# A change to a kernel

A Trainium2 kernel in Tile. Each change is traced through the code before it is run; then its result is given, and at the end why.

## The inputs

From the reference program:

~~~python
D_MODEL = 1024
BATCH = 1
SEQ = 512
DEPTH = 2
F32 = jnp.float32
PLE_DIM = 256
EPS = 1e-6
NEG = -1e30
TINY = 1e-30
SSD_W = D_MODEL
SSD_HEAD_DIM = 64
SSD_H = SSD_W // SSD_HEAD_DIM
SSD_G = 2
SSD_HG = SSD_H // SSD_G
SSD_N = 128
SSD_CONV = 5
SSD_XBC = SSD_W + 2 * SSD_G * SSD_N
SSD_CHUNK = 64
HG_W = D_MODEL
HG_HEAD_DIM = 128
HG_H = HG_W // HG_HEAD_DIM
HG_CHUNK = 16
ML_W = D_MODEL
ML_HEAD_DIM = 128
ML_H = ML_W // ML_HEAD_DIM
ML_CHUNK = 64
N_BRANCH = 3
D_FF = 2816
FFN_CONV = 3
IN_SIZES = (SSD_W, SSD_XBC, 2 * SSD_H,
            HG_W, 2 * HG_W, HG_W, HG_W,
            ML_W, ML_W, ML_W, 2 * ML_H, 2 * ML_H, ML_W,
            N_BRANCH * D_MODEL)
N_IN = sum(IN_SIZES)
kernel_name = 'bidir_hybrid_ssd_hgrn2_mlstm_block'
~~~

The reference program's inputs, by name, type and shape:

~~~text
x: float32 [1, 512, 1024]
p: float32 [2, 1, 512, 256]
norm_mix_g: float32 [2, 1024]
w_in: float32 [2, 1024, 14912]
ssd_conv_w: float32 [2, 5, 1536]
ssd_conv_b: float32 [2, 1536]
ssd_dt_bias: float32 [2, 2, 16]
ssd_a_log: float32 [2, 2, 16]
ssd_d: float32 [2, 16]
ssd_norm_g: float32 [2, 1024]
hg_lb_raw: float32 [2, 2, 1024]
hg_norm_g: float32 [2, 1024]
ml_i_bias: float32 [2, 2, 8]
ml_f_bias: float32 [2, 2, 8]
ml_norm_g: float32 [2, 1024]
w_br_ssd: float32 [2, 1024, 1024]
w_br_hg: float32 [2, 1024, 1024]
w_br_ml: float32 [2, 1024, 1024]
w_out: float32 [2, 1024, 1024]
norm_ffn_g: float32 [2, 1024]
w_up: float32 [2, 1024, 5632]
ffn_conv_w: float32 [2, 3, 5632]
ffn_conv_b: float32 [2, 5632]
w_down: float32 [2, 2816, 1024]
w_ple: float32 [2, 256, 1024]
w_ple_gate: float32 [2, 1024, 1024]
final_norm_g: float32 [1024]
~~~

## The kernel

This version passes the check below. Parts that the changes do not touch are left out, as marked.

~~~python
import concourse.bass as bass
import concourse.tile as tile
from concourse import mybir
F32 = mybir.dt.float32
F32R = mybir.dt.float32r
AF = mybir.ActivationFunctionType
ALU = mybir.AluOpType
PSUM = bass.MemoryType.PSUM
ENGS = (mybir.EngineType.PE, mybir.EngineType.Activation, mybir.EngineType.DVE)
DRAM = bass.MemoryType.DRAM
D, S, L, DFF, EPS, NEG, TINY = 1024, 512, 2, 2816, 1e-6, -1e30, 1e-30
C = 128
WPRI = 100
NPRI = 120
XPRI = 100
DTMIN = 1e-20
ORDER = "a a a a a z z a b S z z b b b b b g z z 0 0 0 z 0 z 0 1 g 1 g 1 1 g g 1 g 0 g g 0 1"
NF = DFF // 128
Z0, XBC0, DT0, GQ0, GF0, GI0, GG0 = 0, 1024, 2560, 2592, 3616, 5664, 6688
MQ0, MK0, MV0, MI0, MF0, MO0, GA0 = 7712, 8736, 9760, 10784, 10800, 10816, 11840
FPART = ((0, 8), (8, 15), (15, 22))
def _unit_plan():
    r = lambda a, n: list(range(a, a + n))
    k8 = list(range(8))
    u = [("s0", "w_in", k8, r(DT0, 32) + r(MI0, 16) + r(MF0, 16))]
    def win(name, c0):
        u.append((name, "w_in", k8, r(c0, 128)))
    for g in range(2):
        for i in range(4):
            win(f"xs{4 * g + i}", XBC0 + 512 * g + 128 * i)
        win(f"sB{g}", XBC0 + 1024 + 128 * g)
        win(f"sC{g}", XBC0 + 1280 + 128 * g)
        for i in range(4):
            win(f"z{4 * g + i}", Z0 + 512 * g + 128 * i)
    def wtok(name, c0):
        for i in range(2):
            u.append((f"{name}{i}", "w_in", list(range(4 * i, 4 * i + 4)), r(c0, 256)))
    for h in range(8):
        if h % 2 == 0:
            wtok(f"gv{h}", GI0 + 128 * h)
        for n, c0 in (("gq", GQ0), ("gf0", GF0), ("gf1", GF0 + 1024), ("gg", GG0)):
            win(f"{n}_{h}", c0 + 128 * h)
    for h in range(8):
        if h % 2 == 0:
            wtok(f"mv{h}", MV0 + 128 * h)
        for n, c0 in (("mq", MQ0), ("mk", MK0), ("mo", MO0)):
            win(f"{n}_{h}", c0 + 128 * h)
    for b, wn in enumerate(("w_br_ssd", "w_br_hg", "w_br_ml")):
        for i in range(8):
            win(f"ga{b}{i}", GA0 + 1024 * b + 128 * i)
            u.append((f"br{b}{i}", wn, k8, r(128 * i, 128)))
    for i in range(8):
        u.append((f"wo{i}", "w_out", k8, r(128 * i, 128)))
    for j in range(NF):
        u.append((f"ua{j}", "w_up", k8, r(128 * j, 128)))
        u.append((f"uv{j}", "w_up", k8, r(DFF + 128 * j, 128)))
    for n, (a, b) in enumerate(FPART):
        for i in range(8):
            u.append((f"dn{n}{i}", "w_down", list(range(a, b)), r(128 * i, 128)))
    for i in range(8):
        u.append((f"pg{i}", "w_ple_gate", k8, r(128 * i, 128)))
    for i in range(2):
        u.append((f"pl{i}", "w_ple", [0, 1], r(512 * i, 512)))
    return u
PLAN = _unit_plan()
FIRST = ("s0", "xs0", "xs1")
UOFF = {}
# ... lines 68 to 71 left out
ULAYER = _o
_PC = [("mix", 8), ("cw", 60), ("cb", 12), ("sng", 8), ("hng", 8), ("mng", 8), ("ffg", 8),
       ("fw", 132), ("fb", 44), ("lb", 32), ("fin", 8)]
PCOL = {}
# ... lines 76 to 79 left out
NPC = _o
ROW = {"dtb": (0, 32), "alog": (32, 32), "ib": (64, 16), "fb": (80, 16), "sd": (96, 16)}
NROW = 112
CON = {"ident": (0, 128), "trif": (128, 128), "trib": (256, 128), "mnf": (384, 128), "mnb": (512, 128),
       "elast": (640, 128), "efirst": (768, 128), "hgm": (896, 448)}
NCON = 1344
def fap(t, off, dims):
    return bass.AP(t.tensor, t.offset + off, [t.ap[0]] + dims)
class Body:
    def __init__(self, tc, xT, pT, wf, par, rows, con, out):
        self.tc, self.nc = tc, tc.nc
        self.xT, self.pT, self.wf, self.par, self.rows, self.con, self.out = xT, pT, wf, par, rows, con, out
    def t2(self, name, cols=512, dt=F32):
        return self.sp.tile([128, cols], dt, name=name, tag="t2", padded_shape=[128, 512])
    def tx(self, name, cols=512, tag="xd"):
        return self.xp[tag].tile([128, cols], F32, name=name, tag=tag, padded_shape=[128, 512])
    def t4(self, name, cols=1024):
        return self.sp4.tile([128, cols], F32, name=name, tag="t4", padded_shape=[128, 1032])
    def big(self, name, dt=F32):
        return self.sp.tile([128, S], dt, name=name, tag="t2", padded_shape=[128, 512])
    def bank(self, name):
        return self.ps.tile([128, 512], F32, name=name, tag="sc")
    def pbank(self, name):
        return self.pp.tile([128, 512], F32, name=name, tag="pj")
    def pc(self, name, i):
        return self.part[:, PCOL[name][0] + i:PCOL[name][0] + i + 1]
    def c(self, name):
        o, n = CON[name]
        return self.cont[:, o:o + n]
    def mm(self, *a, **k):
        return self.nc.tensor.matmul(*a, **k)
    def transposes(self, src, ps=None):
        ps = self.bank("tp") if ps is None else ps
        for i, x in enumerate(src):
            self.nc.tensor.transpose(ps[:, i * C:i * C + C], x, self.c("ident"))
        return ps
    def weights(self, name, l=None):
        with self.tc.high_priority(offset=WPRI):
            return self.weights_split(self.weights_load(name, l))
    def weights_load(self, name, l=None):
        off, nk, ncol = UOFF[name]
        n = nk * ncol
        off += (self.l if l is None else l) * ULAYER
        raw = self.wp.tile([128, n], F32, name="wraw", tag="wraw", padded_shape=[128, 1024])
        self.nc.sync.dma_start(raw, self.wf[off:off + 128 * n].rearrange("(p n) -> p n", p=128))
        return raw, nk
    def weights_split(self, raw):
        raw, nk = raw
        n = raw.shape[1]
        hi = self.wp.tile([128, n], F32R, name="whi", tag="whi", padded_shape=[128, 1024])
        lo = self.wp.tile([128, n], F32R, name="wlo", tag="wlo", padded_shape=[128, 1024])
        self.split(raw, hi, lo)
        v = lambda t: t.rearrange("p (k c) -> p k c", k=nk)
        return v(hi), v(lo)
    def proj(self, w, xh, xl, name, c0=0):
        wh, wl = self.weights(w) if isinstance(w, str) else w
        nk = wh.shape[1]
        ps = self.pbank(name)
        for k in range(nk):
            a, b = wh[:, k, c0:c0 + 128], wl[:, k, c0:c0 + 128]
            self.mm(ps, a, xh[k], start=k == 0, stop=False)
            self.mm(ps, a, xl[k], start=False, stop=False)
            self.mm(ps, b, xh[k], start=False, stop=k == nk - 1)
        return ps
    def uproj(self, w):
        return self.proj(w, self.uh, self.ul, w)
    def split(self, src, hi, lo, scale=None):
        nc = self.nc
        if scale is None:
            nc.scalar.copy(hi, src)
            nc.vector.tensor_tensor(lo, src, hi.bitcast(F32), op=ALU.subtract)
        else:
            nc.scalar.activation(hi, src, AF.Copy, scale=scale)
            nc.vector.scalar_tensor_tensor(lo, src, scale, hi.bitcast(F32), op0=ALU.mult, op1=ALU.subtract)
    def ssq(self, n, add=None, temp=None, whole=False):
        return dict(ps=self.bank("ssq"), n=n, i=0, acc=None, add=add or self.nc.gpsimd,
                    whole=whole, temp=temp or (lambda name: self.tx(name, tag="sq")))
    def ssq_add(self, q, x):
        nc = self.nc
# ... lines 159 to 165 left out
            q["add"].tensor_tensor(q["acc"], q["acc"], sq, op=ALU.add)
        if last:
            self.mm(q["ps"][:, 0:4], self.ones, self.zero4, start=True, stop=False)
            self.ssq_cols(q["ps"], q["acc"], q["whole"])
            if not q["whole"]:
                self.ssq_cols(q["ps"], sq, True)
    def ssq_cols(self, ps, sq, last):
        for t in range(4):
            self.mm(ps[:, t:t + 1], sq[:, t * C:t * C + C], self.ones1, start=False, stop=last and t == 3)
    def ssq_rows(self, q, scale, eps):
        return self.ssq_bcast(self.rstd(q["ps"][:, 0:4], scale, eps))
    def ssq_bcast(self, r):
        rb = self.bank("rb")
        for t in range(4):
            self.bcast_rows(rb[:, t * C:t * C + C], r[:, t:t + 1])
        return rb
    def rstd(self, ss, scale, eps):
        ms = self.sm.tile([128, 4], F32, name="ms", tag="ms")
        self.nc.vector.tensor_scalar(ms, ss, scale, eps, op0=ALU.mult, op1=ALU.add)
        r = self.sm.tile([128, 4], F32, name="rs", tag="rs")
        self.nc.gpsimd.tensor_tensor(r, ms, self.mhalf.to_broadcast([128, 4]), op=ALU.pow)
        return r
    def bcast_rows(self, ps, col):
        self.mm(ps, col.to_broadcast([128, 128]), self.c("ident"), start=True, stop=True)
    def norm_apply(self, h, rb, g):
        with self.tc.high_priority(offset=NPRI):
            self.norm_split(h, rb, g)
    def norm_split(self, h, rb, g):
        nc = self.nc
        self.uh = [self.up.tile([128, S], F32R, name="uh", tag=f"uh{i}") for i in range(8)]
        self.ul = [self.up.tile([128, S], F32R, name="ul", tag=f"ul{i}") for i in range(8)]
        for i in range(8):
            u = self.t2("u")
            nc.vector.scalar_tensor_tensor(u, h[i], self.pc(g, i), rb, op0=ALU.mult, op1=ALU.mult)
            self.split(u, self.uh[i], self.ul[i])
    def scalars_ssd(self):
        nc, sm = self.nc, self.lsm
# ... lines 203 to 205 left out
        for t in range(4):
            nc.tensor.transpose(p4[:, t, :], raw[:, t * C:t * C + C], self.c("ident")[0:64, 0:64])
        rw = lambda n: self.rowt[:, ROW[n][0]:ROW[n][0] + ROW[n][1]].unsqueeze(1).to_broadcast([128, 4, ROW[n][1]])
        x = sm.tile([128, 4, 48], F32, name="spx")
        ii = sm.tile([128, 4, 16], F32, name="ii")
        nc.vector.tensor_tensor(x[:, :, 0:32], p4[:, :, 0:32], rw("dtb"), op=ALU.add)
        nc.vector.tensor_tensor(ii, p4[:, :, 32:48], rw("ib"), op=ALU.add)
        nc.vector.scalar_tensor_tensor(x[:, :, 32:48], p4[:, :, 48:64], -1.0, rw("fb"),
                                       op0=ALU.mult, op1=ALU.subtract)
        fl = lambda t: t.rearrange("p a b -> p (a b)")
        xf = fl(x)
        e = sm.tile([128, 192], F32, name="spe")
        nc.vector.scalar_tensor_tensor(e, xf, -1.0, xf, op0=ALU.mult, op1=ALU.min)
        nc.scalar.activation(e, e, AF.Exp)
        r = sm.tile([128, 192], F32, name="spr")
        nc.vector.tensor_scalar_add(r, e, 2.0)
        nc.vector.reciprocal(r, r)
        nc.vector.tensor_tensor(r, r, e, op=ALU.mult)
        q = sm.tile([128, 192], F32, name="spq")
        nc.vector.tensor_tensor(q, r, r, op=ALU.mult)
        nc.vector.tensor_scalar_mul(e, q, 2.0 / 17)
        for n in (15, 13, 11, 9, 7, 5, 3):
            nc.vector.scalar_tensor_tensor(e, e, 2.0 / n, q, op0=ALU.add, op1=ALU.mult)
        nc.vector.scalar_tensor_tensor(e, e, 2.0, r, op0=ALU.add, op1=ALU.mult)
        sp = sm.tile([128, 4, 48], F32, name="sp")
        nc.vector.scalar_tensor_tensor(fl(sp), xf, 0.0, e, op0=ALU.max, op1=ALU.add)
        self.dt = sp[:, :, 0:32]
        a = sm.tile([128, 32], F32, name="acoef")
        nc.scalar.activation(a, self.rowt[:, ROW["alog"][0]:ROW["alog"][0] + 32], AF.Exp)
        la = sm.tile([128, 4, 48], F32, name="la")
        nc.vector.scalar_tensor_tensor(la[:, :, 0:32], self.dt, -1.0,
                                       a.unsqueeze(1).to_broadcast([128, 4, 32]),
                                       op0=ALU.mult, op1=ALU.mult)
        nc.vector.tensor_scalar_mul(la[:, :, 32:48], sp[:, :, 32:48], -1.0)
        self.la = la
        ps = self.bank("cum")
        cf = ps[:, 0:192].rearrange("p (t c) -> p t c", t=4)
        cb = ps[:, 192:384].rearrange("p (t c) -> p t c", t=4)
        self.mm(ps[:, 0:192], self.c("trif"), fl(la), start=True, stop=True)
        self.mm(ps[:, 192:384], self.c("trib"), fl(la), start=True, stop=True)
        ac = sm.tile([128, 4, 48], F32, name="ac")
        for lo, n in ((0, 16), (32, 8)):
            nc.vector.tensor_copy(ac[:, :, lo:lo + n], cf[:, :, lo:lo + n])
            nc.vector.tensor_copy(ac[:, :, lo + n:lo + 2 * n], cb[:, :, lo + n:lo + 2 * n])
        self.ac = ac
        self.nac = sm.tile([128, 4, 16], F32, name="nac")
        nc.vector.tensor_scalar_mul(self.nac, ac[:, :, 16:32], -1.0)
        self.dac = sm.tile([128, 4, 16], F32, name="dac")
        nc.vector.tensor_tensor(self.dac, ac[:, :, 16:32], ac[:, :, 0:16], op=ALU.subtract)
        self.dtf = sm.tile([128, 4, 16], F32, name="dtf")
        nc.vector.tensor_scalar_max(self.dtf, self.dt[:, :, 0:16], DTMIN)
        self.dtq = sm.tile([128, 4, 16], F32, name="dtq")
        nc.vector.reciprocal(self.dtq, self.dtf)
        nc.vector.tensor_tensor(self.dtq, self.dtq, self.dt[:, :, 16:32], op=ALU.mult)
        ps = self.bank("acr")
        for t in range(4):
            nc.tensor.transpose(ps[0:32, t * C:t * C + C], ac[:, t, 0:32], self.c("ident"))
        acr = self.t2("acr")[0:32, :]
        nc.vector.tensor_copy(acr, ps[0:32, :])
        nc.sync.dma_start(self.acd, acr)
        ps = self.bank("tot")
        self.mm(ps[:, 0:192], self.ones, fl(la), start=True, stop=True)
        tot = sm.tile([128, 4, 48], F32, name="tot")
        nc.vector.tensor_copy(fl(tot), ps[:, 0:192])
        ea = sm.tile([128, 4, 32], F32, name="ea")
        nc.scalar.activation(ea, ac[:, :, 0:32], AF.Exp)
        for lo in (8, 24):
            nc.vector.tensor_scalar_mul(ea[:, :, lo:lo + 8], ea[:, :, lo:lo + 8], 0.5)
        dec = sm.tile([128, 4, 32], F32, name="dec")
        nc.scalar.activation(dec, tot[:, :, 0:32], AF.Exp)
        we = sm.tile([128, 4, 32], F32, name="we")
        nc.vector.tensor_tensor(we, tot[:, :, 0:32], ac[:, :, 0:32], op=ALU.subtract)
        nc.scalar.activation(we, we, AF.Exp)
        nc.vector.tensor_tensor(we, we, self.dt, op=ALU.mult)
        self.ea, self.dec, self.we = ea, dec, we
        self.tot, self.ii = tot, ii
    def scalars_ml(self):
        nc, sm, la, ac, ii = self.nc, self.lsm, self.la, self.ac, self.ii
        fl = lambda t: t.rearrange("p a b -> p (a b)")
        b16 = ac[:, :, 32:48]
        lf = la[:, :, 32:48]
        mcol = self.bank("mcol")
        for d in range(2):
            rows = []
            for src in (lf, ii):
                pr = self.bank("rowp")
                for t in range(4):
                    nc.tensor.transpose(pr[0:8, t * C:t * C + C], src[:, t, 8 * d:8 * d + 8], self.c("ident"))
                rt = self.t2("mrow")
                nc.vector.tensor_copy(rt[0:8, :], pr[0:8, :])
                rows.append(rt[0:8, :])
            m = self.t2("mrows")[0:8, :]
            if d == 0:
                nc.vector.tensor_tensor_scan(m, rows[0], rows[1], NEG, op0=ALU.add, op1=ALU.max)
            else:
                nc.vector.tensor_tensor_scan(m[:, ::-1], rows[0][:, ::-1], rows[1][:, ::-1], NEG,
                                             op0=ALU.add, op1=ALU.max)
            for t in range(4):
                nc.tensor.transpose(mcol[:, 16 * t + 8 * d:16 * t + 8 * d + 8], m[:, t * C:t * C + C],
                                    self.c("ident")[0:8, 0:8])
        mc = sm.tile([128, 4, 16], F32, name="mc")
        nc.vector.tensor_copy(fl(mc), mcol[:, 0:64])
        ps = self.bank("mend")
        self.mm(ps[:, 0:64], self.c("elast"), fl(mc), start=True, stop=True)
        self.mm(ps[:, 64:128], self.c("efirst"), fl(mc), start=True, stop=True)
        me = sm.tile([128, 6, 16], F32, name="me")
        nc.vector.memset(me, 0.0)
# ... lines 313 to 315 left out
        g = sm.tile([128, 4, 16], F32, name="mg")
        nc.vector.tensor_tensor(g, ii, b16, op=ALU.subtract)
        rt = sm.tile([128, 4, 16], F32, name="mrt")
        nc.vector.tensor_tensor(rt, b16, mc, op=ALU.subtract)
        self.mg = g
        ps = self.bank("mrr")
# ... lines 322 to 326 left out
        wi = sm.tile([128, 4, 16], F32, name="wi")
        mp = sm.tile([128, 4, 16], F32, name="mp")
# ... lines 329 to 331 left out
        nc.vector.tensor_scalar_min(wi, wi, 0.0)
        nc.scalar.activation(wi, wi, AF.Exp)
        wk = sm.tile([128, 4, 16], F32, name="wk")
        mt = self.tot[:, :, 32:48]
        nc.vector.tensor_tensor(wk, g, mt, op=ALU.add)
        nc.vector.tensor_tensor(wk, wk, me[:, 1:5, :], op=ALU.subtract)
        nc.vector.tensor_scalar_min(wk, wk, 0.0)
        nc.scalar.activation(wk, wk, AF.Exp)
        md = sm.tile([128, 4, 16], F32, name="md")
        nc.vector.tensor_tensor(md, mp, mt, op=ALU.add)
        nc.vector.tensor_tensor(md, md, me[:, 1:5, :], op=ALU.subtract)
        nc.vector.tensor_scalar_min(md, md, 0.0)
        nc.scalar.activation(md, md, AF.Exp)
        em = sm.tile([128, 4, 16], F32, name="em")
        nc.vector.tensor_scalar(em, mc, -1.0, 88.0, op0=ALU.mult, op1=ALU.min)
        nc.scalar.activation(em, em, AF.Exp)
        self.wi, self.wk, self.md, self.em = wi, wk, md, em
    def conv_silu(self, ps, i, dst, twice):
        nc = self.nc
        acc = self.t2("cacc")
        w = lambda j: self.pc("cw", 5 * i + j)
        nc.scalar.activation(acc, ps, AF.Identity, bias=self.pc("cb", i), scale=w(2))
        for j in (0, 1, 3, 4):
            o = j - 2
            a, b = max(0, -o), min(S, S - o)
            nc.vector.scalar_tensor_tensor(acc[:, a:b], ps[:, a + o:b + o], w(j), acc[:, a:b],
                                           op0=ALU.mult, op1=ALU.add)
        self.silu(dst, acc, twice)
    def silu(self, dst, x, twice):
        if twice:
            self.nc.scalar.activation(dst, x, AF.Tanh, scale=0.5)
            self.nc.vector.scalar_tensor_tensor(dst, dst, 1.0, x, op0=ALU.add, op1=ALU.mult)
        else:
            self.nc.scalar.activation(dst, x, AF.Silu)
    def first_banks(self):
        return [self.pbank("s0")[0:64, :], self.pbank("xs0"), self.pbank("xs1")]
    def first_proj(self, ps, w, k, xh, xl):
        for p, (wh, wl) in zip(ps, w):
            self.mm(p, wh[:, k, :], xh, start=k == 0, stop=False)
            self.mm(p, wh[:, k, :], xl, start=False, stop=False)
            self.mm(p, wl[:, k, :], xh, start=False, stop=k == 7)
    def begin(self, cp):
        nc, tc = self.nc, self.tc
        with tc.manual_schedule(engines={mybir.EngineType.SP}), tc.high_priority(offset=10000):
            g0 = self.t2("g0", 8)
            o = PCOL["mix"][0]
            nc.sync.dma_start(g0, self.par[0, :, o:o + 8])
            raw = [self.weights_load(FIRST[0])]
            for i in range(8):
                self.h.append(self.big("h"))
                nc.sync.dma_start(self.h[i], self.xT[i * C:i * C + C, :])
            raw += [self.weights_load(n) for n in FIRST[1:]]
            self.layer_params()
        x = [(self.big("xh", F32R), self.big("xl", F32R)) for _ in range(8)]
        w, ps = [], self.first_banks()
        with tc.manual_schedule(engines=set(ENGS)), tc.high_priority(offset=10000):
            self.setup(cp)
            ssq = self.ssq(8, nc.vector, lambda n: self.tx(n, tag="xd"), whole=True)
            first = lambda k, n: self.first_proj(ps[n:n + 1], w[n:n + 1], k, *x[k])
            w.append(self.weights_split(raw[0]))
            for i in range(8):
                self.split(self.h[i], *x[i], scale=g0[:, i:i + 1])
                first(i, 0)
                self.ssq_add(ssq, self.h[i])
            w.append(self.weights_split(raw[1]))
            for i in range(2):
                first(i, 1)
            rb = self.ssq_rows(ssq, 1.0 / D, EPS)
            w.append(self.weights_split(raw[2]))
            for i in range(2, 8):
                first(i, 1)
            for i in range(8):
                first(i, 2)
        with tc.high_priority(offset=XPRI):
            self.s0r, rs = self.t2("s0r")[0:64, :], self.t2("rs")
            out = [self.s0r, self.tx("xsr", tag="ti"), self.tx("xsr", tag="ti")]
            nc.scalar.copy(rs, rb)
            for n in range(3):
                nc.vector.tensor_tensor(out[n], rs[0:64, :] if n == 0 else rs, ps[n], op=ALU.mult)
        nc.sync.dma_start(self.cont[:, C:], self.con[:, C:])
        return out[1:], rb
    def ssd_proj(self, g, xt, bc, first=()):
        nc = self.nc
        k = 0.5 if g else 1.0
        xt += [self.t2("xt") for _ in range(4)]
        for i in range(4):
            ps = first[i] if i < len(first) else self.uproj(f"xs{4 * g + i}")
            xc = self.t2("xc")
            self.conv_silu(ps, 4 * g + i, xc, g)
            tp = self.transposes([xc[:, t * C:t * C + C] for t in range(4)])
            for t in range(4):
                nc.scalar.activation(xt[t][:, i * C:i * C + C], tp[:, t * C:t * C + C], AF.Copy, scale=k)
            yield
        bc += [self.t2("bch"), self.t2("cch"), self.t2("bt")]
# ... lines 426 to 430 left out
    def ssd_gate(self, i, sz):
        sz.append(self.t2("sz"))
        self.silu(sz[-1], self.uproj(f"z{i}"), i >= 4)
    def ssd_scan(self, g, xt, bc, vs, yh, yl):
        nc = self.nc
        bch, cch, bt = bc
        hs = lambda a, c, d: a[:, c, 16 * d + 8 * g:16 * d + 8 * g + 8]
        h8 = lambda a, c, d: hs(a, c, d).unsqueeze(2).to_broadcast([128, 8, 64])
        v8 = lambda t: t.rearrange("p (h c) -> p h c", h=8)
        def state_next(c, d, prev):
            xw = self.tx("xw", tag="xw")
            nc.gpsimd.tensor_tensor(v8(xw), v8(xt[c]), h8(self.we, c, d), op=ALU.mult)
            ps = self.bank("sps")
            self.mm(ps, bt[:, c * C:c * C + C], xw, start=True, stop=True)
            dst = self.t2("sst")
            if prev is None:
                nc.scalar.copy(dst, ps)
            else:
                nc.vector.tensor_tensor(v8(dst), v8(prev), h8(self.dec, c, d), op=ALU.mult)
                nc.vector.tensor_tensor(dst, dst, ps, op=ALU.add)
            return dst
        sb = [None] * 4
        for c in (3, 2, 1):
            sb[c - 1] = state_next(c, 1, sb[c])
        yield
        sf = None
        dsk = self.rowt[:, ROW["sd"][0] + 8 * g:ROW["sd"][0] + 8 * g + 8].unsqueeze(2).to_broadcast([128, 8, 64])
        for c in range(4):
            cs = slice(c * C, c * C + C)
            pcb = self.bank("pcb")
            self.mm(pcb[:, 0:C], bch[:, cs], cch[:, cs], start=True, stop=True)
            cbm = []
            for tri in ("trif", "trib"):
                t = self.sm.tile([128, 128], F32, name="cb", tag=f"cb{tri}")
                nc.vector.scalar_tensor_tensor(t, pcb[:, 0:C], 0.25 if g else 1.0, self.c(tri),
                                               op0=ALU.mult, op1=ALU.mult)
                cbm.append(t)
            rows = []
            for d in range(2):
                e = self.t4("att").rearrange("p (h l) -> p h l", h=8)
                nc.sync.dma_start(e, self.acd[16 * d + 8 * g:16 * d + 8 * g + 8, cs].partition_broadcast(128))
                rows.append(e)
            xs, xd = self.tx("xsk"), self.tx("xdt")
            nc.gpsimd.tensor_tensor(v8(xd), v8(xt[c]), hs(self.dtf, c, 0).unsqueeze(2).to_broadcast([128, 8, 64]),
                                    op=ALU.mult)
            nc.gpsimd.tensor_tensor(v8(xs), v8(xt[c]), dsk, op=ALU.mult)
            for h in range(8):
                hd = 8 * g + h
                nc.vector.scalar_tensor_tensor(rows[0][:, h, :], rows[0][:, h, :], self.dac[:, c, hd:hd + 1],
                                               rows[1][:, h, :], op0=ALU.add, op1=ALU.min)
                nc.scalar.activation(rows[0][:, h, :], rows[0][:, h, :], AF.Exp, bias=self.nac[:, c, hd:hd + 1])
            att = rows[1]
            for h in range(8):
                nc.vector.scalar_tensor_tensor(att[:, h, :], cbm[1], self.dtq[:, c, 8 * g + h:8 * g + h + 1], cbm[0],
                                               op0=ALU.mult, op1=ALU.add)
            nc.vector.tensor_tensor(att, att, rows[0], op=ALU.mult)
            py = self.bank("py")
            for h in range(8):
                self.mm(py[:, h * 64:h * 64 + 64], att[:, h, :], xd[:, h * 64:h * 64 + 64], start=True, stop=True)
            new = state_next(c, 0, sf) if c < 3 else None
            y = xt[c]
            nc.vector.tensor_tensor(y, xs, py, op=ALU.add)
            for d, st in ((0, sf), (1, sb[c])):
                if st is None:
                    continue
                pi = self.bank("pint")
                self.mm(pi, cch[:, cs], st, start=True, stop=True)
                tmp = self.tx("ssi", tag="ti")
                nc.vector.tensor_tensor(v8(tmp), v8(pi), h8(self.ea, c, d), op=ALU.mult)
                nc.gpsimd.tensor_tensor(y, y, tmp, op=ALU.add)
            sf = new
            yield
        ssq = self.ssq(4, whole=True)
        for i in range(4):
            tp = self.transposes([xt[c][:, i * C:i * C + C] for c in range(4)])
            nc.vector.tensor_tensor(vs[i], vs[i], tp, op=ALU.mult)
            self.ssq_add(ssq, vs[i])
        yield
        rb = self.ssq_rows(ssq, 1.0 / 512, 4 * EPS if g else EPS)
        for i in range(4):
            nc.vector.scalar_tensor_tensor(vs[i], vs[i], self.pc("sng", 4 * g + i), rb, op0=ALU.mult, op1=ALU.mult)
            self.split(vs[i], yh[4 * g + i], yl[4 * g + i])
        yield
    def values(self, w, v):
        ws = [self.weights(f"{w}0"), self.weights(f"{w}1")]
        for t in range(4):
            ps = self.pbank(w)
            for k in range(8):
                a, b = self.uh[k][:, t * C:t * C + C], self.ul[k][:, t * C:t * C + C]
                wh, wl = (x[:, k % 4, :] for x in ws[k // 4])
                self.mm(ps[:, 0:256], a, wh, start=k == 0, stop=False)
                self.mm(ps[:, 0:256], a, wl, start=False, stop=False)
                self.mm(ps[:, 0:256], b, wh, start=False, stop=k == 7)
            self.nc.scalar.copy(v[:, t, :, 0:128], ps[:, 0:256].rearrange("p (h c) -> p h c", h=2))
    def hg_proj(self, h):
# ... lines 526 to 530 left out
        F = self.t4("hF").rearrange("p (d t) -> p d t", d=2)
        K = self.t4("hK").rearrange("p (d t) -> p d t", d=2)
# ... lines 533 to 551 left out
    def hg_scan(self, h, q, F, K, v, gs, yh, yl):
        nc = self.nc
        Q = self.t4("hQ").rearrange("p (d t) -> p d t", d=2)
        kk = self.t2("hkk")
        for d in range(2):
            nc.vector.tensor_tensor(Q[:, 1 - d, :], q, F[:, d, :], op=ALU.mult)
        nc.gpsimd.tensor_tensor(kk, K[:, 0, :], K[:, 1, :], op=ALU.add)
        blk = self.t2("hblk")
        at = self.t2("hat")
        at3 = at.rearrange("p (c t) -> p c t", c=4)
        def products(ps, slot, m, kc=None):
            for c in range(4):
                o = (c % 2) * 256 + slot * 64
                for b in range(2):
# ... lines 566 to 568 left out
                    if m == 0:
                        self.mm(out, kk[:, t0:t0 + 64], q[:, t0:t0 + 64], start=True, stop=True, tile_position=pos)
                    elif m == 64:
                        t1 = c * C + 64 * (1 - b)
                        self.mm(out, K[:, b, t0:t0 + 64], Q[:, 1 - b, t1:t1 + 64], start=True, stop=True,
                                tile_position=pos)
                    else:
                        self.mm(out, kc[:, t0:t0 + 64], fap(Q, t0, [[2 * m, 32 // m], [512 + m, 2], [1, m]]),
                                start=True, stop=True, tile_position=pos)
        def mix(t, m):
            return fap(t, 0, [[2 * m, 256 // m], [512 + m, 2], [1, m]])
        def masked(ps, lvl, n, dst):
            for j in range(2):
                mk = self.tx("hmk", 128 * n, "ti")
                v = lambda t: t.rearrange("p (c l) -> p c l", c=2)
                nc.vector.tensor_tensor(v(mk), v(ps[j])[:, :, 0:64 * n],
                                        self.c("hgm")[:, 64 * lvl:64 * (lvl + n)].unsqueeze(1).to_broadcast([128, 2, 64 * n]),
                                        op=ALU.mult)
                nc.vector.tensor_reduce(dst[:, 128 * j:128 * j + 128].rearrange("p (c t) -> p c t", c=2),
                                        mk.rearrange("p (c l t) -> p c t l", c=2, l=n),
                                        axis=mybir.AxisListType.X, op=ALU.add)
        low = [self.bank("hlow") for _ in range(2)]
        products(low, 0, 0)
        for lvl in range(1, 8):
# ... lines 593 to 598 left out
            if m < 64:
                kc = self.tx("hkc")
                nc.scalar.copy(kc.rearrange("p (n a j) -> p n a j", a=2, j=m), kv)
            products(low, lvl % 4, m, kc)
# ... lines 603 to 615 left out
        for d in range(2):
            order = (0, 1, 2) if d == 0 else (3, 2, 1)
            kp = self.transposes([K[:, d, c * C:c * C + C] for c in order])
            kt = self.tx("hkt", 384, "xw")
            nc.scalar.copy(kt, kp[:, 0:384])
            ps = self.bank("hsp")
            for j, c in enumerate(order):
                self.mm(ps[:, j * C:j * C + C], kt[:, j * C:j * C + C], v[:, c, :], start=True, stop=True)
            stt = self.t2("hst", 384)
            nc.scalar.copy(stt[:, 0:C], ps[:, 0:C])
# ... lines 626 to 632 left out
        for c in range(4):
            cs = slice(c * C, c * C + C)
            terms = [(at3[:, c, :], v[:, c, :])]
            if st[0][c] is not None:
                terms.append((Q[:, 1, cs], st[0][c]))
            if st[1][c] is not None:
                terms.append((Q[:, 0, cs], st[1][c]))
            for j, (a, x) in enumerate(terms):
                self.mm(po[:, cs], a, x, start=j == 0, stop=j == len(terms) - 1)
        ss = self.sm.tile([128, 4], F32, name="hss", tag="hss")
# ... lines 643 to 670 left out
    def ml_scan(self, h, q, k, v, so, yh, yl):
        nc = self.nc
        qk = self.bank("mqk")
        for c in range(4):
            cs = slice(c * C, c * C + C)
            self.mm(qk[:, cs], k[:, cs], q[:, cs], start=True, stop=True)
        e = self.t4("me", 1024).rearrange("p (d t) -> p d t", d=2)
        for d in range(2):
            nc.sync.dma_start(e[:, d, :], self.rtd[8 * d + h].partition_broadcast(128))
            mn = self.c("mnf") if d == 0 else self.c("mnb")
            for c in range(4):
                cs = slice(c * C, c * C + C)
                nc.vector.scalar_tensor_tensor(e[:, d, cs], e[:, d, cs], self.mg[:, c, 8 * d + h:8 * d + h + 1], mn,
                                               op0=ALU.add, op1=ALU.add)
        nc.scalar.activation(e, e, AF.Exp)
        nc.vector.tensor_tensor(e, e, qk.unsqueeze(1).to_broadcast([128, 2, 512]), op=ALU.mult)
        kt = self.t2("mkts")
        nc.scalar.copy(kt, self.transposes([k[:, c * C:c * C + C] for c in range(4)]))
# ... lines 689 to 691 left out
        for d in range(2):
            c = 0 if d == 0 else 3
            self.mm(edge[:, d * 129:d * 129 + 129], e[:, d, c * C:c * C + C], v[:, c, :], start=True, stop=True)
        nc.scalar.copy(n[:, 0, 0, :], edge[:, 0:129])
        nc.scalar.copy(n[:, 1, 3, :], edge[:, 129:258])
        for d in range(2):
            hd = 8 * d + h
            o = orders[d]
            wv = self.tx("mwv", 387, "xd").rearrange("p (c n) -> p c n", c=3)
            sp = self.bank("msp")
            for j, c in enumerate(o):
                nc.vector.tensor_scalar_mul(wv[:, j, :], v[:, c, :], self.wk[:, c, hd:hd + 1])
                self.mm(sp[:, j * 129:j * 129 + 129], kt[:, c * C:c * C + C], wv[:, j, :], start=True, stop=True)
            cst = self.tx("mcs", 387, "xw").rearrange("p (c n) -> p c n", c=3)
            nc.scalar.copy(cst[:, 0, :], sp[:, 0:129])
            for j in (1, 2):
                nc.vector.scalar_tensor_tensor(cst[:, j, :], cst[:, j - 1, :], self.md[:, o[j], hd:hd + 1],
                                               sp[:, j * 129:j * 129 + 129], op0=ALU.mult, op1=ALU.add)
            pi, pd = self.bank("mint"), self.bank("mdia")
            lo = 1 if d == 0 else 0
            for j, c0 in enumerate(o):
                c = c0 + (1 if d == 0 else -1)
                x = slice((c - lo) * 129, (c - lo) * 129 + 129)
                self.mm(pi[:, x], q[:, c * C:c * C + C], cst[:, j, :], start=True, stop=True)
            for c in range(lo, lo + 3):
                x = slice((c - lo) * 129, (c - lo) * 129 + 129)
                self.mm(pd[:, x], e[:, d, c * C:c * C + C], v[:, c, :], start=True, stop=True)
            r3 = lambda t: t[:, 0:387].rearrange("p (c n) -> p c n", c=3)
            dst = n[:, d, lo:lo + 3, :]
            nc.vector.tensor_tensor(dst, r3(pi), self.wi[:, lo:lo + 3, hd:hd + 1].to_broadcast([128, 3, 129]),
                                    op=ALU.mult)
            nc.vector.tensor_tensor(dst, dst, r3(pd), op=ALU.add)
        den = self.sm.tile([128, 2, 4], F32, name="mden", tag="mden")
        dv = n[:, :, :, 128]
        nc.vector.scalar_tensor_tensor(den, dv, -1.0, dv, op0=ALU.mult, op1=ALU.max)
        nc.vector.tensor_tensor(den, den, fap(self.em, h, [[8, 2], [16, 4]]), op=ALU.max)
        nc.vector.reciprocal(den, den)
        hsum = self.t2("mh").rearrange("p (c n) -> p c n", c=4)
        st = self.sm.tile([128, 4, 6], F32, name="mst", tag="mst")
        mv = self.sm.tile([128, 4, 2], F32, name="mmv", tag="mmv")
# ... lines 732 to 746 left out
    def gate(self, b, i):
        th = self.t2("gth")
        self.nc.scalar.activation(th, self.uproj(f"ga{b}{i}"), AF.Tanh, scale=0.5)
        return th
    def branch(self, b, i, y, th=None):
        nc = self.nc
        th = self.gate(b, i) if th is None else th
        pb = self.proj(f"br{b}{i}", y[0], y[1], "pbr")
        nc.vector.scalar_tensor_tensor(th, th, 1.0, pb, op0=ALU.add, op1=ALU.mult)
        if b == 0:
            self.merged[i] = th
        else:
            m = self.merged[i]
            nc.gpsimd.tensor_tensor(m, m, th, op=ALU.add)
    def layer_params(self):
        nc, l, sm = self.nc, self.l, self.lsm
        self.part = sm.tile([128, NPC], F32, name="part")
        nc.sync.dma_start(self.part, self.par[l])
        self.rowt = sm.tile([128, NROW], F32, name="rowt")
        nc.sync.dma_start(self.rowt, self.rows[l].partition_broadcast(128))
        pcs = lambda n: self.part[:, PCOL[n][0]:PCOL[n][0] + PCOL[n][1]]
        if l:
            raw = pcs("lb")
            mx = sm.tile([128, 16], F32, name="lbm")
            e = sm.tile([128, 32], F32, name="lbe")
            s = sm.tile([128, 16], F32, name="lbs")
            nc.vector.tensor_tensor(mx, raw[:, 0:16], raw[:, 16:32], op=ALU.max)
            for j in range(2):
                nc.vector.tensor_tensor(e[:, 16 * j:16 * j + 16], raw[:, 16 * j:16 * j + 16], mx, op=ALU.subtract)
            nc.scalar.activation(e, e, AF.Exp)
            nc.vector.tensor_tensor(s, e[:, 0:16], e[:, 16:32], op=ALU.add)
            nc.vector.reciprocal(s, s)
            self.lbt = sm.tile([128, 16], F32, name="lbt")
            self.omt = sm.tile([128, 16], F32, name="omt")
            nc.vector.tensor_tensor(self.lbt, e[:, 16:32], s, op=ALU.mult)
            nc.vector.tensor_scalar(self.omt, self.lbt, -1.0, 1.0, op0=ALU.mult, op1=ALU.add)
    def pair(self):
        return self.big("yh", F32R), self.big("yl", F32R)
    def mixer(self, first):
# ... lines 786 to 788 left out
        ys = yt(ys)
        ga, sz, xt, bc = [], [[], []], [[], []], [[], []]
        sp = [self.ssd_proj(g, xt[g], bc[g], () if g else first) for g in range(2)]
        sg = [self.ssd_scan(g, xt[g], bc[g], sz[g], *ys) for g in range(2)]
        for step in ORDER.split():
            if step in ("a", "b"):
# ... lines 795 to 800 left out
            elif step == "g":
                ga.append(self.gate(0, len(ga)))
            else:
                next(sg[int(step)])
        yg, ym, fin = [], [], None
        for h in range(8):
# ... lines 807 to 810 left out
            if fin:
                next(fin)
            yg.append(self.pair())
            fin = self.hg_scan(h, *p, *yg[h])
            next(fin)
# ... lines 816 to 819 left out
        for h in range(8):
            p = self.ml_proj(h)
            next(fin)
            ym.append(self.pair())
            fin = self.ml_scan(h, *p, *ym[h])
            next(fin)
# ... lines 826 to 833 left out
        mm = []
        for i in range(8):
            mm.append(self.pair())
            self.split(self.merged[i], *mm[i], scale=0.5)
        mm = yt(mm)
        pt = self.ple_load(self.l)
        src = self.xT if self.l == 0 else self.hd
        self.h = []
        ssq = self.ssq(8)
        for i in range(8):
# ... lines 844 to 847 left out
            self.ssq_add(ssq, t)
            self.h.append(t)
        rb = self.ssq_rows(ssq, 1.0 / D, EPS)
        if self.l == 0:
# ... lines 852 to 854 left out
    def ffn_conv(self, ps, i, name):
        nc = self.nc
        acc = self.t2(name)
        w = lambda j: self.pc("fw", 3 * i + j)
        nc.scalar.activation(acc, ps, AF.Identity, bias=self.pc("fb", i), scale=w(1))
        nc.vector.scalar_tensor_tensor(acc[:, 1:S], ps[:, 0:S - 1], w(0), acc[:, 1:S], op0=ALU.mult, op1=ALU.add)
        nc.vector.scalar_tensor_tensor(acc[:, 0:S - 1], ps[:, 1:S], w(2), acc[:, 0:S - 1], op0=ALU.mult, op1=ALU.add)
        return acc
    def ffn(self):
        nc, h = self.nc, self.h
        for n, (j0, j1) in enumerate(FPART):
            sh, sl = [], []
            for j in range(j0, j1):
# ... lines 868 to 870 left out
                nc.vector.tensor_tensor(a, a, v, op=ALU.mult)
                sh.append(self.big("sh", F32R))
                sl.append(self.t2("sl", dt=F32R))
                self.split(a, sh[-1], sl[-1])
            for i in range(8):
                ps = self.proj(f"dn{n}{i}", sh, sl, "pdn")
                nc.vector.tensor_tensor(h[i], h[i], ps, op=ALU.add)
    def ple_load(self, l):
        ph, pl = [], []
        for i in range(2):
            t = self.t2("pt")
            self.nc.sync.dma_start(t, self.pT[l, i * C:i * C + C, :])
            ph.append(self.t2("ph", dt=F32R))
            pl.append(self.t2("pl", dt=F32R))
            self.split(t, ph[i], pl[i])
        return ph, pl
    def ple_proj(self, l, half, p):
        w = self.weights(f"pl{half}", l)
        for i in range(4):
            t = self.t2("pp")
            self.nc.scalar.copy(t, self.proj(w, *p, "ppl", 128 * i))
            self.nc.sync.dma_start(self.ppd[l, 4 * half + i], t)
    def ple(self):
        nc, h = self.nc, self.h
        hh = [self.up.tile([128, S], F32R, name="hh", tag=f"uh{i}") for i in range(8)]
        hl = [self.up.tile([128, S], F32R, name="hl", tag=f"ul{i}") for i in range(8)]
# ... lines 897 to 901 left out
        for i in range(8):
# ... lines 903 to 909 left out
            if self.l < L - 1:
                nc.sync.dma_start(self.hd[i * C:i * C + C, :], h[i])
        rb = self.ssq_rows(ssq, 1.0 / D, EPS)
        if self.l < L - 1:
            self.ple_proj(self.l + 1, 0, pt)
        return rb
    def setup(self, cp):
        nc = self.nc
        self.cont = cp.tile([128, NCON], F32, name="cont")
        nc.sync.dma_start(self.cont[:, 0:C], self.con[:, 0:C])
        self.ones = cp.tile([128, 128], F32, name="ones")
        nc.vector.memset(self.ones, 1.0)
        self.ones1 = self.ones[:, 0:1]
        self.zero4 = cp.tile([128, 4], F32, name="zero4")
        nc.vector.memset(self.zero4, 0.0)
        self.mhalf = cp.tile([128, 1], F32, name="mhalf")
        nc.scalar.activation(self.mhalf, self.ones1, AF.Copy, scale=-0.5)
    def run(self):
        tc, nc = self.tc, self.nc
        with (tc.tile_pool(name="cp", bufs=1) as cp, tc.tile_pool(name="sm", bufs=2) as self.sm,
              tc.tile_pool(name="lsm", bufs=1) as self.lsm,
              tc.tile_pool(name="wp", bufs=3) as self.wp, tc.tile_pool(name="up", bufs=1) as self.up,
              tc.tile_pool(name="sp", bufs=37) as self.sp,
              tc.tile_pool(name="xd", bufs=4) as xd, tc.tile_pool(name="xw", bufs=2) as xw,
              tc.tile_pool(name="ti", bufs=2) as ti, tc.tile_pool(name="sq", bufs=2) as sqp,
              tc.tile_pool(name="sp4", bufs=6) as self.sp4,
              tc.tile_pool(name="dr", bufs=1, space=DRAM) as dr,
              tc.tile_pool(name="pp", bufs=4, space=PSUM) as self.pp,
              tc.tile_pool(name="ps", bufs=4, space=PSUM) as self.ps):
            self.xp = {"xd": xd, "xw": xw, "ti": ti, "sq": sqp}
            self.hd = dr.tile([D, S], F32, name="hd")
            self.acd = dr.tile([32, S], F32, name="acd")
            self.rtd = dr.tile([16, S], F32, name="rtd")
            self.ppd = dr.tile([L, 8, 128, S], F32, name="ppd")
            self.l = 0
            self.h = []
            first, rb = self.begin(cp)
            for l in range(L):
                self.l = l
                if l:
                    self.layer_params()
                self.norm_apply(self.h, rb, "mix")
                if l:
                    ps, w = self.first_banks(), [self.weights(n) for n in FIRST]
                    for k in range(8):
                        self.first_proj(ps, w, k, self.uh[k], self.ul[k])
                    self.s0r = self.t2("s0r")[0:64, :]
                    nc.scalar.copy(self.s0r, ps[0])
                    self.mixer(ps[1:])
                else:
                    self.mixer(first)
                self.ffn()
                rb = self.ple()
            for i in range(8):
                o = self.t2("o")
                nc.vector.scalar_tensor_tensor(o, self.h[i], self.pc("fin", i), rb, op0=ALU.mult, op1=ALU.mult)
                nc.sync.dma_start(self.out[i * C:i * C + C, :], o)
def _layout(inputs):
    import numpy as np
    f = {k: np.ascontiguousarray(v) for k, v in inputs.items()}
    xT = np.ascontiguousarray(f["x"][0].T)
# ... lines 971 to 982 left out
    for l in range(L):
        src = {"mix": f["norm_mix_g"][l], "cb": f["ssd_conv_b"][l], "sng": f["ssd_norm_g"][l],
               "hng": f["hg_norm_g"][l], "mng": f["ml_norm_g"][l], "ffg": f["norm_ffn_g"][l],
               "fb": f["ffn_conv_b"][l], "lb": f["hg_lb_raw"].reshape(-1), "fin": f["final_norm_g"]}
        src = {k: v.reshape(-1, 128).T for k, v in src.items()}
        src["cw"] = f["ssd_conv_w"][l].reshape(5, 12, 128).transpose(2, 1, 0).reshape(128, 60)
        src["fw"] = f["ffn_conv_w"][l].reshape(3, 44, 128).transpose(2, 1, 0).reshape(128, 132)
        for k, (o, n) in PCOL.items():
            par[l][:, o:o + n] = src[k]
    rows = np.empty((L, NROW), np.float32)
    for l in range(L):
        src = {"dtb": f["ssd_dt_bias"][l], "alog": f["ssd_a_log"][l], "ib": f["ml_i_bias"][l],
               "fb": f["ml_f_bias"][l], "sd": f["ssd_d"][l]}
        for k, (o, n) in ROW.items():
            rows[l, o:o + n] = src[k].reshape(-1)
    i = np.arange(128)
    s, t = i[:, None], i[None, :]
    con = np.zeros((128, NCON), np.float32)
    put = lambda k, v: con.__setitem__((slice(None), slice(CON[k][0], CON[k][0] + CON[k][1])), v)
    put("ident", s == t)
    put("trif", s <= t)
    put("trib", s >= t)
    put("mnf", np.where(s <= t, 0.0, NEG))
    put("mnb", np.where(s >= t, 0.0, NEG))
    put("elast", (s == 127) & (t >= 0))
    put("efirst", (s == 0) & (t >= 0))
    sl, tl = s % 64, i[None, :64]
    hm = [sl == tl] + [(sl // (2 * m) == tl // (2 * m)) & (sl // m != tl // m) for m in (1, 2, 4, 8, 16, 32)]
    put("hgm", np.concatenate(hm, 1))
    return {"xT": xT, "pT": pT, "wf": wf, "par": par, "rows": rows, "con": con}
def kernel(**inputs):
    import concourse.bacc as bacc
    from concourse.bass_utils import run_bass_kernel_spmd
    arrays = _layout(inputs)
    nc = bacc.Bacc("TRN2", target_bir_lowering=False, num_devices=1)
    args = [nc.dram_tensor(n, a.shape, mybir.dt.from_np(a.dtype), kind="ExternalInput").ap() for n, a in arrays.items()]
    args.append(nc.dram_tensor("out", (D, S), F32, kind="ExternalOutput").ap())
    with tile.TileContext(nc) as tc:
        Body(tc, *args).run()
    r = run_bass_kernel_spmd(nc, [arrays], core_ids=[0])
    return r.results[0]["out"].T.reshape(1, S, D)
~~~

## The check

Each version is built for the chip and then run in the instruction-level simulator with its race detector on. The run must end, and the outputs must be finite and agree with the reference within bounds. A version can fail by a data race, a semaphore race, a deadlock, NaN or inf, wrong values, a read of memory that it has not written, or a refusal by the build. The simulator fills memory that was never written with NaN and refuses most reads of bytes that still belong to an earlier tile. Tile gives a tile its slot at its first write; tiles of one tag take their slots in the order in which the code first writes them, while other ready work may be reordered; a deadlock over slots is found when the kernel is built.

## Change 1, to the kernel above

~~~diff
--- before.py
+++ after.py
@@ -14,6 +14,7 @@
 NPRI = 120
 XPRI = 100
 DTMIN = 1e-20
+BIG = 1e30
 ORDER = "a a a a a z z a b S z z b b b b b g z z 0 0 0 z 0 z 0 1 g 1 g 1 1 g g 1 g 0 g g 0 1"
 NF = DFF // 128
 Z0, XBC0, DT0, GQ0, GF0, GI0, GG0 = 0, 1024, 2560, 2592, 3616, 5664, 6688
@@ -248,15 +249,10 @@
             nc.vector.tensor_copy(ac[:, :, lo:lo + n], cf[:, :, lo:lo + n])
             nc.vector.tensor_copy(ac[:, :, lo + n:lo + 2 * n], cb[:, :, lo + n:lo + 2 * n])
         self.ac = ac
-        self.nac = sm.tile([128, 4, 16], F32, name="nac")
-        nc.vector.tensor_scalar_mul(self.nac, ac[:, :, 16:32], -1.0)
-        self.dac = sm.tile([128, 4, 16], F32, name="dac")
-        nc.vector.tensor_tensor(self.dac, ac[:, :, 16:32], ac[:, :, 0:16], op=ALU.subtract)
-        self.dtf = sm.tile([128, 4, 16], F32, name="dtf")
-        nc.vector.tensor_scalar_max(self.dtf, self.dt[:, :, 0:16], DTMIN)
-        self.dtq = sm.tile([128, 4, 16], F32, name="dtq")
-        nc.vector.reciprocal(self.dtq, self.dtf)
-        nc.vector.tensor_tensor(self.dtq, self.dtq, self.dt[:, :, 16:32], op=ALU.mult)
+        self.nb = sm.tile([128, 4, 32], F32, name="nb")
+        nc.vector.tensor_scalar_max(self.nb, self.dt, DTMIN)
+        nc.scalar.activation(self.nb, self.nb, AF.Ln)
+        nc.vector.tensor_tensor(self.nb, self.nb, ac[:, :, 0:32], op=ALU.subtract)
         ps = self.bank("acr")
         for t in range(4):
             nc.tensor.transpose(ps[0:32, t * C:t * C + C], ac[:, t, 0:32], self.c("ident"))
@@ -465,28 +461,23 @@
                 nc.vector.scalar_tensor_tensor(t, pcb[:, 0:C], 0.25 if g else 1.0, self.c(tri),
                                                op0=ALU.mult, op1=ALU.mult)
                 cbm.append(t)
-            rows = []
+            xs = self.tx("xsk")
+            nc.gpsimd.tensor_tensor(v8(xs), v8(xt[c]), dsk, op=ALU.mult)
+            es = []
             for d in range(2):
                 e = self.t4("att").rearrange("p (h l) -> p h l", h=8)
                 nc.sync.dma_start(e, self.acd[16 * d + 8 * g:16 * d + 8 * g + 8, cs].partition_broadcast(128))
-                rows.append(e)
-            xs, xd = self.tx("xsk"), self.tx("xdt")
-            nc.gpsimd.tensor_tensor(v8(xd), v8(xt[c]), hs(self.dtf, c, 0).unsqueeze(2).to_broadcast([128, 8, 64]),
-                                    op=ALU.mult)
-            nc.gpsimd.tensor_tensor(v8(xs), v8(xt[c]), dsk, op=ALU.mult)
-            for h in range(8):
-                hd = 8 * g + h
-                nc.vector.scalar_tensor_tensor(rows[0][:, h, :], rows[0][:, h, :], self.dac[:, c, hd:hd + 1],
-                                               rows[1][:, h, :], op0=ALU.add, op1=ALU.min)
-                nc.scalar.activation(rows[0][:, h, :], rows[0][:, h, :], AF.Exp, bias=self.nac[:, c, hd:hd + 1])
-            att = rows[1]
-            for h in range(8):
-                nc.vector.scalar_tensor_tensor(att[:, h, :], cbm[1], self.dtq[:, c, 8 * g + h:8 * g + h + 1], cbm[0],
-                                               op0=ALU.mult, op1=ALU.add)
-            nc.vector.tensor_tensor(att, att, rows[0], op=ALU.mult)
+                for h in range(8):
+                    hd = 16 * d + 8 * g + h
+                    nc.scalar.activation(e[:, h, :], e[:, h, :], AF.Exp, bias=self.nb[:, c, hd:hd + 1])
+                nc.vector.scalar_tensor_tensor(e, e, BIG, cbm[d].unsqueeze(1).to_broadcast([128, 8, 128]),
+                                               op0=ALU.min, op1=ALU.mult)
+                es.append(e)
+            att = es[0]
+            nc.vector.tensor_tensor(att, att, es[1], op=ALU.add)
             py = self.bank("py")
             for h in range(8):
-                self.mm(py[:, h * 64:h * 64 + 64], att[:, h, :], xd[:, h * 64:h * 64 + 64], start=True, stop=True)
+                self.mm(py[:, h * 64:h * 64 + 64], att[:, h, :], xt[c][:, h * 64:h * 64 + 64], start=True, stop=True)
             new = state_next(c, 0, sf) if c < 3 else None
             y = xt[c]
             nc.vector.tensor_tensor(y, xs, py, op=ALU.add)
~~~

### Trace

1. The diff, hunk by hunk.
- Hunk 1 adds the constant `BIG = 1e30`.
- Hunk 2, in `scalars_ssd`, removes `nac`, `dac`, `dtf`, `dtq` (pool `lsm`, [128,4,16] each). It adds `nb` [128,4,32] in `lsm`, written by a VectorE max, a ScalarE `Ln` and a VectorE subtract.
- Hunk 3, in `ssd_scan`, drops tile `xd` (tag `xd`) and moves `xs` ahead of the DMAs. Each `e` (tag `t4`, [128,8,128]) gets eight `Exp` with bias `nb[:, c, hd]`, then one min/mult with `cbm[d]`. `att = es[0] + es[1]`. The `py` matmuls read `xt[c]` in place of `xd`.

2. Do the removed names have other readers? In the printed code `nac`, `dac`, `dtf`, `dtq` are read only in the lines that hunk 3 deletes. Parts of `scalars_ssd`, `scalars_ml`, `ssd_proj` and `mixer` are left out and are not guessed at.

3. Who writes `nb`? `tensor_scalar_max(self.nb, self.dt, DTMIN)` writes all [128,4,32] from `self.dt = sp[:, :, 0:32]`, with matching shapes. `ac[:, :, 0:32]` is written by the `(0, 16)` trip of the copy loop: columns 0:16 from `cf` and 16:32 from `cb`. `Ln` sees at least 1e-20, so it returns at least about -46.05. The Trainium skill, "ScalarE: Activation LUTs", warns that a function missing from the active table set gives wrong results silently, and states that the compiler back end places a load ahead of each activation that needs one. So `nb = ln(dt) - ac`, finite and fully written.

4. Indices. `hd = 16*d + 8*g + h` is 0 for (d,g,h) = (0,0,0), 15 for (0,1,7), 19 for (1,0,3) and 31 for (1,1,7), all below 32. The DMA reads `acd[16*d + 8*g : +8, cs]`, so `e[:, h, :]` holds row `hd`, the same column as the bias. `acd` row r, column `t*C + p`, holds `ac[p, t, r]`. The bias is a float32 [128,1] SBUF pointer, legal for ScalarE.

5. Algebra where the mask is 1. Partition s is the source token and free index t is the target.
- New: `e_d[s,h,t] = exp(ac_d[t] - ac_d[s] + ln dt_d[s])`, multiplied by `cbm[d]`.
- Old exponent: `min(af[t] + ab[s] - af[s], ab[t]) - ab[s] = min(af[t]-af[s], ab[t]-ab[s])`. It was multiplied by `cbm[1]*dtb/dtf + cbm[0]`, and `xd` carried `dtf`.
- `la = -dt*a` is at most 0. `trif` (s <= t) gives a forward running sum and `trib` a backward one.
- For s < t the forward difference is at most 0 and the backward difference at least 0, so the old min picks forward and the term is `cb*dtf*exp(af[t]-af[s])`. The new form gives the same term.
- For s > t the mirror case holds with `dtb`. For s = t both give `cb*(dtf+dtb)`.
- `cbm[0]` is `trif` and `cbm[1]` is `trib`, matching d. Dropping `xd` is consistent because dt now sits in the bias.

6. The masked half. For d = 0 and s > t the exponent is `af[t] - af[s] + ln dt[s]`, which equals the sum of `dt*a` over tokens t+1..s, plus `ln dt`. That sum is positive. The old code never fed such a value to `Exp`, since its min held the argument at or below 0. The new code runs `nc.scalar.activation(e[:, h, :], e[:, h, :], AF.Exp, bias=...)` with nothing ahead of it but the DMA. Can the argument pass ln(3.4e38), about 88.7?
- At s = 127, t = 0 the sum spans 127 tokens, so a mean `dt*a` above about 0.70 overflows. At s = 64, t = 0 the threshold is about 1.4.
- `dt` is the softplus of a projection of a normalised input plus `dtb`, and `a = exp(alog)`. The input draw is not printed.
- With `a` = 8, a mean `dt` near 0.09 is enough. With `a` = 16, about 0.044 is enough.
- There are 32 head-direction columns, 4 chunks and 2 layers, which gives 256 sums, and one above the threshold suffices.
- The constant `BIG` and the old min both point to this range being reached.
So `Exp` very likely writes +inf into `e` in SBUF, though the input values that settle it are not shown.

7. Does the next line close it? `scalar_tensor_tensor(e, e, BIG, cbm[d]..., op0=ALU.min, op1=ALU.mult)` gives `min(inf, 1e30) = 1e30`, times `cbm`, where `pcb * k * tri` is 0, so the product is 0. No NaN reaches `att`, `py` or the output. Where the mask is 1 the value is at most `dt`, far under `BIG`. The clamp comes one instruction after the overflow, so the infinity stands in the output of `Exp` and in the input of the min. The check counts NaN or inf met on the way. The passing code clamps before `Exp` wherever a positive argument can arise: `tensor_scalar(em, mc, -1.0, 88.0, op0=ALU.mult, op1=ALU.min)` and `tensor_scalar_min(wi, wi, 0.0)`. The Trainium skill does not say how the simulator treats an intermediate infinity. The final numbers are protected and the intermediate tile is not.

8. Operands of that instruction. `e` is [128,8,128]. `cbm[d].unsqueeze(1).to_broadcast([128, 8, 128])` has a zero step on a free dim only. Both are SBUF and start at partition 0. The Trainium skill, "VectorE: DVE Perf Modes", names differing start partitions of SBUF inputs as the condition for refusal and differing quadrants for the hang, and neither holds here. The add of `es[0]` and `es[1]` also starts at partition 0.

9. The moved read of `xt[c]`. It is written by four `Copy` activations in `ssd_proj`, covering columns 0:512. For h = 7 the slice is 448:512, in bounds, float32 like `att`. It is overwritten by `nc.vector.tensor_tensor(y, xs, py, op=ALU.add)` with `y = xt[c]`. That instruction reads the whole of `py`, so it depends on all eight matmuls completing. The other readers, GpSimd's `xs` and `xw` products, are earlier accesses to the same tile, and Tile adds the write-after-read waits for them. The removed GpSimd `xd` product ordered only `xd` itself.

10. Slots and space. Tag `t4` still takes two tiles per chunk, d = 0 then d = 1, of 6 buffers, and both are freed after the add and the matmuls. Tag `xd` takes one tile per chunk instead of two. `lsm` loses 4 × 256 B and gains 512 B per partition. The `py` matmuls keep `start=True, stop=True` on disjoint columns of one bank, so nothing accumulates. Pressure only falls, and no new slot cycle forms.

11. Weighing. No race, unwritten read, deadlock or illegal operand turned up, and the masked result equals the old algebra. The one exposure is the unclamped `Exp` of step 6, independent of schedule and met in the first chunks of layer 0 if any head's decay sum exceeds 88.7. A pass needs either sums that stay below that bound or a check that tolerates an infinity removed by the following min. The forecast is that the run fails on inf in `e` at the new `Exp`, with a pass as the second most likely result.

Verdict before the run: it produces NaN or inf (chance of passing: 36 in 100).

### Result

The version produced NaN or inf.

~~~text
NonfiniteError: dt.float32@att_1208_set:[[1032, 128], [1, 128]]_acted has 45 nonfinite elements, 0.274658203125%
~~~

## Trying a fix

Step 6 names this fault. The 45 nonfinite elements are 0.2747% of one 128 by 128 head slice of `att`, after the new `Exp`. The argument, bias included, needs an upper bound before `Exp`; the min with `BIG` comes one instruction late.

~~~diff
--- before.py
+++ after.py
@@ -468,7 +468,7 @@
                 e = self.t4("att").rearrange("p (h l) -> p h l", h=8)
                 nc.sync.dma_start(e, self.acd[16 * d + 8 * g:16 * d + 8 * g + 8, cs].partition_broadcast(128))
-                for h in range(8):
-                    hd = 16 * d + 8 * g + h
-                    nc.scalar.activation(e[:, h, :], e[:, h, :], AF.Exp, bias=self.nb[:, c, hd:hd + 1])
+                nc.vector.tensor_tensor(e, e, hs(self.nb, c, d).unsqueeze(2).to_broadcast([128, 8, 128]), op=ALU.add)
+                nc.vector.tensor_scalar_min(e, e, 60.0)
+                nc.scalar.activation(e, e, AF.Exp)
                 nc.vector.scalar_tensor_tensor(e, e, BIG, cbm[d].unsqueeze(1).to_broadcast([128, 8, 128]),
                                                op0=ALU.min, op1=ALU.mult)
~~~

The argument of `Exp` is now at most 60, so its result stays near 1.1e26 and the zeros of `cbm[d]` remove the masked half. Unmasked arguments are at most `ln(dt)`, which the cap should not touch. `hs` picks the same eight columns as `hd`. No tile or slot is added. The remaining risk is rounding in `ln(dt) - ac` where `ac` is large, or a second fault hidden behind the infinity; both look small. Chance of passing: 88 in 100.

The patched version passed the check.

The run confirms that bounding the argument before `Exp` cures the fault: the overflow itself is gone, and the change's `ln(dt)` form stays. The patched version was not run on a chip. It gives up the bias fused into the activation: `Exp` now waits for the add and the min over all eight heads. The later min with `BIG` is redundant, since e^60 is near 1.1e26. No other printed place needs mending.

## Why change 1 failed

The rule comes from the message and the check: a nonfinite result of an `Exp` fails even if the next instruction masks it. Before the change, `op0=ALU.add, op1=ALU.min` on `rows[0]` and the bias `self.nac` gave `min(af[t]-af[s], ab[t]-ab[s])`, at most 0 up to rounding, ahead of `Exp`.

By the code only the checker objects: min(inf, 1e30) times a zero mask is 0. The failing version's outputs and chip behaviour are not run.

The trace in hindsight. Step 2 is false where it finds the reads only in the lines that hunk 3 deletes: lines of `scalars_ssd` that hunk 2 deletes also read `dtf` and `dtq`. Step 6 decided it, and its divisions and its count hold (88.7/127 = 0.70, 88.7/64 = 1.39, 32 × 4 × 2 = 256). Its thresholds leave out the `ln dt` that the step itself puts in the exponent: with `a` = 16 and every `dt` at 0.044 the largest argument is about 89.4 - 3.1 = 86.3, below 88.7, so that `dt` is not quite enough. Step 7 placed the clamp one instruction late, but its "clamps before `Exp` wherever a positive argument can arise" is false: the `Exp` of `alog` that writes `a` has no clamp, and `ml_scan` adds the `mnf`/`mnb` mask instead. The result settles both open doubts: the inputs do overflow, and the simulator rejects this intermediate infinity. The message does not confirm step 11's "first chunks of layer 0". The patched version keeps the algebra of step 5 and the moved read of step 9, and its outputs agree with the reference within the bounds. It also removes `nac`, `dac`, `dtf` and `dtq`, so no left-out line that ran needs them, which step 2 had to leave open.

To carry over. When a change moves a causal mask or clamp from before an `Exp` to after it, compute the largest argument in the masked half over the whole chunk and compare it with 88.7.
